# A change to a kernel

A Trainium2 kernel in raw Bass. Each change is traced through the code before it is run; then its result is given, and at the end why.

## The inputs

From the reference program:

~~~python
D_MODEL = 1024
BATCH = 1
SEQ = 256
DEPTH = 1
EPS = 1e-6
CONV_WIDTH = 4
N_BRANCHES = 3
GMLP_WIDTH = D_MODEL
GMLP_GROUPS = 8
GMLP_GROUP_DIM = GMLP_WIDTH // GMLP_GROUPS
GMLP_CHUNK = 128
LRU_WIDTH = D_MODEL
LRU_HEADS = 8
LRU_HEAD_DIM = LRU_WIDTH // LRU_HEADS
LRU_C = 8.0
SSD_WIDTH = D_MODEL
SSD_HEAD_DIM = 64
SSD_HEADS = SSD_WIDTH // SSD_HEAD_DIM
SSD_GROUPS = 4
SSD_HEADS_PER_GROUP = SSD_HEADS // SSD_GROUPS
SSD_STATE = 128
SSD_CHUNK = 128
SSD_CONV_DIM = SSD_WIDTH + 2 * SSD_GROUPS * SSD_STATE
MLP_HIDDEN = 4 * D_MODEL
GMLP_IN = 2 * GMLP_WIDTH
LRU_IN = 2 * LRU_WIDTH
SSD_IN = SSD_WIDTH + SSD_CONV_DIM + SSD_HEADS
GATE_IN = N_BRANCHES * D_MODEL
D_IN = GMLP_IN + LRU_IN + SSD_IN + GATE_IN
SPLIT_POINTS = (GMLP_IN,
                GMLP_IN + LRU_IN,
                GMLP_IN + LRU_IN + SSD_WIDTH,
                GMLP_IN + LRU_IN + SSD_WIDTH + SSD_CONV_DIM,
                GMLP_IN + LRU_IN + SSD_IN)
HEAD_DIM = 64
ATT_HEADS = 8
D_FF = 2816
def setup_inputs(seed=0):
    out = dict(first_inputs(seed))
    for name, value in second_inputs(seed + 1).items():
        if name != "x":
            out[name + "_2"] = value
    return out
def setup_inputs(seed=0):
    import zlib
    import numpy as np
    out = dict(_drawn_inputs(seed))
    spreads = {}
    factors = {'lru_b_r': 8.0,
     'lru_b_i': 6.653,
     'rwkv_w2_2': 2.798,
     'rwkv_k_k_2': 2.768,
     'rwkv_lnx_w_2': 3.679,
     'rwkv_lnx_b_2': 22.2,
     'ffn2_post_g_2': 3.543,
     'attn_out_g_2': 2.824,
     'rwkv_r_k_2': 2.892}
    for name, (base, spread) in spreads.items():
        noise = np.random.default_rng([zlib.crc32(name.encode()), seed]).standard_normal(out[name].shape)
        drawn = base * np.exp(spread * noise) if base else spread * noise
        out[name] = __import__('jax').numpy.asarray(drawn.astype(out[name].dtype))
    for name, factor in factors.items():
        out[name] = (out[name] * factor).astype(out[name].dtype)
    return out
~~~

## The kernel

This version passes the check below. Parts that the changes do not touch are left out, as marked.

~~~python
from contextlib import ExitStack
import numpy as np
import concourse.bass as bass
from concourse import mybir
F32 = mybir.dt.float32
F32R = mybir.dt.float32r
BF16 = mybir.dt.bfloat16
ALU = mybir.AluOpType
ACT = mybir.ActivationFunctionType
AX_X = mybir.AxisListType.X
P = 128
T = 256
D = 1024
KB = D // P
# ... lines 15 to 17 left out
TILE = KB * P
EPS = 1e-6
GN_EPS = 64e-5
SSD_HEADS = 16
# ... lines 22 to 54 left out
def plan():
    segments, start = [], 0
    def seg(name, dram, first, n, operand, kt=KB):
# ... lines 58 to 64 left out
    seg("xb", "w_in", 16, 8, "hn")
# ... lines 66 to 101 left out
def tiles(eng, n, peel=False, unroll=False):
    if unroll:
# ... lines 104 to 117 left out
        yield i, i % RING, i // RING
def at(eng, i, size=1):
    return bass.ds(i * size, size)
class Steps:
    def __init__(self, eng, sem):
        self.eng, self.sem, self.n = eng, sem, 0
    def do(self, ins):
        ins.then_inc(self.sem, 1)
        self.n += 1
    def settle(self, back=0):
        self.eng.wait_ge(self.sem, self.n - back)
SMALL_EVENTS = (
    "x_in consts_in late_in lru_w_in step_v step_a sq rms_mm rms_sqrt hi_ready lo_ready tiles_used evacuated "
    "act_out op_ready zeroed ssd_silu conv_done rs_col_mm dt_mm rs_ready sp_z sp_exp sp_ln sp_u adt acs_mm acs "
    "ds_exp xs_tr xs_ev b_tr b_ev cb_mm cbm xdec st_mm st_ev rb_mm e_min e_exp ex_exp mt ce y_mm y_ev "
    "yz gn_sq gn_mm gn_sqrt gn_done "
    "v_sum_mm v_cent v_sq v_var_mm v_sqrt v_scaled v_norm v_tr v_ev gws mix_mm mix_ev "
    "merged lru_conv ri_mm ri_sig lru_at lru_q lru_sqrt lru_done ssd_done "
    "hid_t hid_w "
    "x_final "
    "rope_in att_in rwkv_in masks_in shifted lora_in w_mm w_sig a_mm a_sig g_mm g_ev kk_sq kk_mm kk_sqrt "
    "lw_scan l_ex ex_exp2 n_exp p_exp bonus_in bonus_mm rope_mm rope_ev "
    "vt_tr vt_ev s_mm s_ev s_red s_exp p_tr p_ev o_mm o_sq o_sqrt o_fin o_tr "
    "v_tok_mm v_tok_ev kka cb_made cbaq_made y_att_ev prod_mm la_ev nt_ev qb_ev ac_ev qc_ev nt_in ct_ev bt_ev tc_first "
    "ttc_first u_mm u_ev t_mm t_ev tt_mm tt_ev bonus_ev y_taken "
    "x_mm x_ev sa_mm sa_ev yy_mm ss_mm ss_ev y_sq y_sqrt y_norm y_fm out_done"
).split()
def allocate(nc, ctx):
    k = Kit()
    k.nc = nc
    def sb(name, shape, dtype=F32):
        return ctx.enter_context(nc.sbuf_tensor(name, shape, dtype))
    k.raw = sb("raw_ring", [P, RING, TILE])
    k.whi = sb("weight_hi", [P, RING, TILE], F32R)
    k.wlo = sb("weight_lo", [P, RING, TILE], F32R)
    k.x = sb("x_stream", [P, KB, T])
    k.cols = sb("cols", [P, NCOLS])
    k.ones = sb("ones", [P, P])
    k.ident = sb("ident", [P, P])
    k.tri = sb("tri", [P, P])
    k.blk = sb("block_ones", [P, P])
    k.rs = sb("rs", [P, T])
    k.sd = sb("sd", [P, T])
    k.eps = sb("eps", [P, 2])
    k.rv = sb("rv", [P, T])
    k.wdt = sb("dt_weight", [P, KB, 16])
    k.wdt_hi = sb("dt_weight_hi", [P, KB, 16], F32R)
    k.wdt_lo = sb("dt_weight_lo", [P, KB, 16], F32R)
    k.pre = sb("pre", [P, RING, T])
    k.small = sb("small", [P, 640])
    arena_floats = 22592
    arena_at = -(-nc.sbuf_base // 32) * 32
    k.arena = sb("arena", [P, arena_floats + 6 * KB * T])
    k.operand = {}
    for n, name in enumerate(("A", "B0", "B1")):
        off = arena_at + 4 * (arena_floats + 2 * n * KB * T)
        k.operand[name] = [
            nc.alloc_sbuf_tensor_at(f"operand_{name}_{part}", [P, KB, T], F32R, offset=off + 4 * h * KB * T)
# ... lines 176 to 182 stand in the diff
    k.s = {name: ctx.enter_context(nc.semaphore(name)) for name in SMALL_EVENTS}
    k.segs = {g.name: g for g in plan()}
    k.total = sum(g.n for g in k.segs.values())
    k.made, n = {}, 0
    for name, blocks, buf in OPERANDS:
        k.made[name] = Operand(n, blocks, k.operand[buf])
        n += blocks
    last_use = {}
    for name, _, buf in OPERANDS:
        k.made[name].free = last_use.get(buf, 0)
        last_use[buf] = max([g.start + g.n for g in k.segs.values() if g.operand == name], default=0)
    k.act_before, k.act_after, n = {}, {}, 0
    for name, blocks in ACT_SEGMENTS:
        k.act_before[name], n = n, n + blocks
        k.act_after[name] = n
    def region(start, blocks, width=T):
        return k.arena[:, start:start + blocks * width].rearrange("p (b t) -> p b t", b=blocks)
    pad = T + 3
# ... lines 201 to 207 stand in the diff
    k.v = region(10288, 8)
    k.u = region(12336, 8)
    k.xb_pad = region(2048, 8, pad)
    k.gt = region(14384, 8)
    k.g = region(16432, 8)
    k.mt = region(16432, 2)
    k.ex = region(16432 + 512, 2, P)
    k.ce = region(16432 + 768, 2, P)
    k.gn_sq = k.gt
    k.vt = region(4144, NCH, D)
    k.m = region(18480, 8)
    k.cbm = region(18480, NCH * GROUPS, P)
    k.bt = k.arena[:, 18480 + 1024:18480 + 1536]
    k.e = region(18480 + 1536, 2)
    k.gn_rs = k.arena[:, 18480:18480 + 512]
    k.gmix = k.arena[:, 18480 + 512:18480 + 1024]
    k.gn_sd = region(18480 + 1024, 2, 512)
    k.wr = region(20528, 8, P)
    k.wi = region(21552, 8, P)
    k.gws = region(20528, 8, P)
    k.bs = region(21552, 8, P)
    k.xb = k.v
    k.r = region(4144, 8)
    k.i = region(4144 + 2048, 8)
    k.a = region(0, 8)
    k.t = region(2048, 8)
    k.sq0 = k.v
    k.sq = k.g
    k.f = k.z
    k.hid = k.v
    k.sg = k.u
    k.stack = sb("stacked_identity", [P, RC])
    k.us = region(0, 15)
    k.upad = region(3840, 15, T + 2)
    k.qkv = region(7712, 12)
    k.gout = region(3072, 4)
    k.lw = region(4096, 8)
    k.kk = region(6144, 4)
    k.reset = k.arena[:, 20000:21024]
    k.bv = region(1024, 4)
    k.y_att = region(10784, 4)
    k.ia = region(11808, 8)
    k.lc = region(13856, 8)
    k.lx = region(15904, 8)
    k.en = region(17952, 8)
    k.kd = region(20000, 8)
    tail = arena_floats
    k.cbaq = k.arena[:, tail + 4096:tail + 12288].rearrange("p (w d b t) -> p w d b t", w=4, d=2, b=AB)
    k.att_v = region(tail, NCH, 512)
    k.att_s = region(tail + 1024, 2, 512)
    k.att_p = region(tail + 2048, 2, 512)
    k.att_o = region(tail + 3072, NCH, 512)
    k.att_mask = region(22048, 2)
    units = lambda start: region(start, 8, RC)
    k.vtok = k.arena[:, 4096:5120].rearrange("p (c b v) -> p c b v", b=AB, c=NRC)
    k.masks = k.arena[:, 5120:6144]
    k.levels = k.masks.rearrange("p (d m t) -> p d m t", d=2, m=8)
    k.nt, k.tc, k.uc = ([units(7680 + 1536 * lane + 512 * n) for lane in range(2)] for n in range(3))
# ... lines 266 to 268 left out
    k.ysq = k.arena[:, 2560:3072].rearrange("p (c b v) -> p c b v", b=AB, c=2)
# ... lines 270 to 272 left out
    k.lora = k.arena[:, tail + 10240:tail + 11776].rearrange("p (w n) -> p w n", w=3)
# ... lines 274 to 292 left out
        self.acs = s[:, 416:448]
# ... lines 294 to 300 left out
def sync_program(k, sp, a, out):
    for seg in k.segs.values():
# ... lines 303 to 314 left out
def gpsimd_program(k, pool):
# ... lines 316 to 321 left out
    before_rwkv = k.segs["out_2"].start + RING - 1
# ... lines 323 to 330 left out
def dense(k, pe, name, peel=False, unroll=False, after=None):
    seg = k.segs[name]
    op = k.made[seg.operand]
    mm = k.nc.tensor.matmul
    for i, j, _ in tiles(pe, seg.n, peel or seg.start == 0, unroll):
        slot = (seg.start + j) % RING
        pe.wait_ge(k.s["lo_ready"], i + (seg.start + 1))
        if seg.start or not isinstance(i, int) or i >= RING:
            pe.wait_ge(k.s["evacuated"], i + (seg.start - RING + 1))
        w_hi, w_lo, ps = k.whi[:, slot, :], k.wlo[:, slot, :], k.slots[slot][:, 0:T]
        for b in range(seg.kt):
            if j == 0:
                pe.wait_ge(k.s["op_ready"], op.base + b + 1)
            n = slice(b * P, (b + 1) * P)
            mm(ps, w_hi[:, n], op.hi[:, b, :], start=b == 0, stop=False)
            mm(ps, w_hi[:, n], op.lo[:, b, :], start=False, stop=False)
            last = mm(ps, w_lo[:, n], op.hi[:, b, :], start=False, stop=b == seg.kt - 1)
        last.then_inc(k.s["tiles_used"], 1)
        if after and isinstance(i, int):
            after(i)
def column_sums(k, src, blocks, bank, weights=None):
    for b in range(blocks):
        last = k.nc.tensor.matmul(bank, (weights or k.ones)[:], src[:, b, :], start=b == 0, stop=b == blocks - 1)
    return last
def tensor_program(k, pe):
    s, mm, c = k.s, k.nc.tensor.matmul, Small(k)
    pe.wait_ge(s["consts_in"], 16 * CONST_DMAS)
    norms = [0]
    def rms_sum(norm, b, src):
        pe.wait_ge(s["sq"], KB * norm + b + 1)
        last = mm(k.bank[0][:, 0:T], k.ones[:], src[:, b, :], start=b == 0, stop=b == KB - 1)
        if b == KB - 1:
            last.then_inc(s["rms_mm"], 1)
    def sums_behind_first(name, src):
        norm = norms[0]
        norms[0] += 1
        def after(i):
            if i == 0:
                for b in range(KB):
                    rms_sum(norm, b, src)
        dense(k, pe, name, peel=True, after=after)
    def sums_of_outputs(name):
        norm = norms[0]
        norms[0] += 1
        dense(k, pe, name, unroll=True, after=lambda i: rms_sum(norm, i - 2, k.sq) if i >= 2 else None)
        for b in (KB - 2, KB - 1):
            rms_sum(norm, b, k.sq)
    sums_behind_first("xbc", k.sq0)
    dense(k, pe, "z")
    for ch in range(NCH):
        last = mm(k.bank[1][:, ch:ch + 1], k.rs[:, ch * P:(ch + 1) * P], k.ident[:, 0:1], start=True, stop=True)
    last.then_inc(s["rs_col_mm"], 1)
    op = k.made["hn"]
    for ch in range(NCH):
        tok = slice(ch * P, (ch + 1) * P)
        for b in range(KB):
            ps = k.bank[2][:, ch * 16:ch * 16 + 16]
            mm(ps, op.hi[:, b, tok], k.wdt_hi[:, b, :], start=b == 0, stop=False)
            mm(ps, op.lo[:, b, tok], k.wdt_hi[:, b, :], start=False, stop=False)
            last = mm(ps, op.hi[:, b, tok], k.wdt_lo[:, b, :], start=False, stop=b == KB - 1)
    last.then_inc(s["dt_mm"], 1)
    dense(k, pe, "v")
    dense(k, pe, "u")
    pe.wait_ge(s["adt"], 1)
    mm(k.bank[1][:, 0:32], k.tri[:], c.adt, start=True, stop=True)
    mm(k.bank[1][:, 32:64], k.ones[:], c.adt, start=True, stop=True).then_inc(s["acs_mm"], 1)
    pe.wait_ge(s["ssd_silu"], 4)
    for n in range(4):
        ch, half = n // 2, n % 2
        if n >= 2:
            pe.wait_ge(s["xs_ev"], n - 1)
        for b in range(4):
            last = k.nc.tensor.transpose(k.bank[2 + n % 2][:, b * P:(b + 1) * P],
                                         k.xc[:, half * 4 + b, ch * P:(ch + 1) * P], k.ident[:])
        last.then_inc(s["xs_tr"], 1)
    pe.wait_ge(s["xs_ev"], 3)
    for g in range(GROUPS):
        last = k.nc.tensor.transpose(k.bank[2][:, g * P:(g + 1) * P], k.xc[:, 8 + g, 0:P], k.ident[:])
    last.then_inc(s["b_tr"], 1)
    for ch in range(NCH):
        if ch == 0:
            pe.wait_ge(s["xs_ev"], 4)
        else:
            pe.wait_ge(s["b_ev"], 1)
        for g in range(GROUPS):
            tok = slice(ch * P, (ch + 1) * P)
            last = mm(k.bank[3 - ch][:, g * P:(g + 1) * P], k.xc[:, 8 + g, tok], k.xc[:, 12 + g, tok],
                      start=True, stop=True)
        last.then_inc(s["cb_mm"], 1)
    pe.wait_ge(s["xdec"], 1)
    pe.wait_ge(s["acs"], 1)
    for half in range(2):
        if half == 1:
            pe.wait_ge(s["cbm"], 2)
        for g in range(2):
            gg = half * 2 + g
            last = mm(k.bank[(1, 2)[half]][:, g * 256:(g + 1) * 256], k.bt[:, gg * P:(gg + 1) * P],
                      k.xdec[:, gg * 256:(gg + 1) * 256], start=True, stop=True)
# ... lines 429 to 446 stand in the diff
        y = k.bank[2 + b % 2]
        if h % 2 == 0 and b >= 2:
            pe.wait_ge(s["y_ev"], b - 1)
        pe.wait_ge(s["ce"], h + 1)
        mm(y[q:q + 64, 0:P], k.xdt[:, 0, h * 64:h * 64 + 64], k.mt[:, h % 2, 0:P], start=True, stop=True)
# ... lines 452 to 458 stand in the diff
    pe.wait_ge(s["act_out"], k.act_after["v"])
    pe.wait_ge(s["y_ev"], 8)
    column_sums(k, k.v, KB, k.bank[2][:, 0:T]).then_inc(s["v_sum_mm"], 1)
    dense(k, pe, "gt")
    pe.wait_ge(s["v_sq"], 2)
    column_sums(k, k.gm_sq, KB, k.bank[3][:, 0:T]).then_inc(s["v_var_mm"], 1)
    dense(k, pe, "gate_c")
    pe.wait_ge(s["gn_done"], 2)
    pe.wait_ge(s["v_norm"], KB)
    for n in range(4):
        ch, half = n // 2, n % 2
        if n >= 2:
            pe.wait_ge(s["v_ev"], n - 1)
        for b in range(4):
            last = k.nc.tensor.transpose(k.bank[n % 2][:, b * P:(b + 1) * P],
                                         k.v[:, half * 4 + b, ch * P:(ch + 1) * P], k.ident[:])
        last.then_inc(s["v_tr"], 1)
    pe.wait_ge(s["gws"], 1)
    pe.wait_ge(s["v_ev"], 4)
    for n in range(4):
        if n >= 2:
            pe.wait_ge(s["mix_ev"], n - 1)
        for g in (2 * n, 2 * n + 1):
            for ch in range(NCH):
                last = mm(k.bank[n % 2][:, (g % 2) * T + ch * P:(g % 2) * T + (ch + 1) * P],
                          k.vt[:, ch, g * P:(g + 1) * P], k.gws[:, g, :], start=True, stop=True)
        last.then_inc(s["mix_mm"], 1)
    dense(k, pe, "branch_c")
    pe.wait_ge(s["lru_w_in"], 32)
    pe.wait_ge(s["lru_conv"], 2)
    for b in range(KB):
        if b >= 2:
            pe.wait_ge(s["ri_sig"], 2 * (b - 1))
        mm(k.bank[2 + b % 2][:, 0:T], k.wr[:, b, :], k.xb[:, b, :], start=True, stop=True)
        mm(k.bank[2 + b % 2][:, T:512], k.wi[:, b, :], k.xb[:, b, :], start=True, stop=True).then_inc(s["ri_mm"], 1)
    dense(k, pe, "gate_a")
    dense(k, pe, "branch_a")
    dense(k, pe, "gate_b")
    dense(k, pe, "branch_b")
    sums_of_outputs("out")
    for c1 in range(UP_CHUNKS):
        dense(k, pe, f"mlp_up{c1}")
        if c1:
            dense(k, pe, f"mlp_down{c1 - 1}")
    sums_of_outputs(f"mlp_down{UP_CHUNKS - 1}")
    def ffn(kind):
        sums_behind_first(f"{kind}_up0", k.sq)
        for c1 in range(1, len(FF2_CHUNKS)):
            dense(k, pe, f"{kind}_up{c1}")
            dense(k, pe, f"{kind}_down{c1 - 1}")
        sums_of_outputs(f"{kind}_down{len(FF2_CHUNKS) - 1}")
    ffn("ffn1")
    sums_behind_first("rwkv_in", k.sq)
    def lora(which, src, banks, half=None):
        rows = slice(0, P) if half is None else slice(64 * half, 64 * half + 64)
        for b in range(AB):
            last = mm(banks[b // 2][:, (b % 2) * T:(b % 2 + 1) * T], k.lora[rows, which, b * P:(b + 1) * P],
# ... lines 516 to 522 left out
    dense(k, pe, "qkv")
# ... lines 524 to 527 left out
    pe.wait_ge(s["evacuated"], k.segs["qkv"].start + 12)
    for b in range(8):
        last = mm(k.slots[b // 2][:, (b % 2) * T:(b % 2 + 1) * T], k.pre[:, 2, 0:P], k.qkv[:, b, :],
# ... lines 531 to 536 left out
    s4 = k.slots
    def by_head(out, lhs, rhs, start=True, stop=True):
        for rows in (slice(0, HD), slice(HD, P)):
            last = mm(out[rows], lhs[rows], rhs[rows], start=start, stop=stop)
        return last
    pe.wait_ge(s["rope_ev"], 4)
    for ch in range(NCH):
        for b in range(AB):
            last = k.nc.tensor.transpose(k.slots[ch][:, b * P:(b + 1) * P],
                                         k.qkv[:, 8 + b, ch * P:(ch + 1) * P], k.ident[:])
        last.then_inc(s["vt_tr"], 1)
    def scores(h):
# ... lines 549 to 551 left out
        for it in range(NCH):
            last = mm(k.slots[2 + h % 2][:, it * T:(it + 1) * T], k.qkv[q:q + 64, h // 2, it * P:(it + 1) * P],
# ... lines 554 to 558 left out
    for h in range(ATT_HEADS + 1):
# ... lines 560 to 570 left out
        if h:
            g = h - 1
            pe.wait_ge(s["p_ev"], g + 1)
            for it in range(NCH):
                for jt in range(NCH):
                    last = mm(k.bank[it][:, g * 64:g * 64 + 64],
# ... lines 577 to 579 left out
        if h == 1:
            pe.wait_ge(s["kk_sq"], 1)
            for b in range(AB):
                last = mm(k.slots[b // 2][:, (b % 2) * T:(b % 2 + 1) * T], k.blk[:], k.en[:, b, :],
# ... lines 584 to 593 left out
        if h == 5:
            pe.wait_ge(s["v_tok_ev"], 2)
            pe.wait_ge(s["bonus_in"], 1)
            for b in range(AB):
                last = mm(s4[b // 2][:, (b % 2) * T:(b % 2 + 1) * T], k.blk[:], k.bonus[:, b, :],
# ... lines 599 to 602 left out
    for b in range(AB):
        for ch in range(NCH):
            last = k.nc.tensor.transpose(k.slots[b // 2][:, (b % 2) * T + ch * P:(b % 2) * T + (ch + 1) * P],
# ... lines 606 to 619 left out
    def heads(bank, u, lhs, rhs, start=True, stop=True, shared=False):
        for rows in (slice(0, HD), slice(HD, P)):
            last = mm(bank[rows, u * RC:(u + 1) * RC], lhs[rows], rhs[rows], start=start, stop=stop,
# ... lines 623 to 653 left out
        bank = k.lane[j % 2][1]
# ... lines 655 to 752 left out
def vector_evacuate(k, v, name, write, first=0, last=None):
    seg = k.segs[name]
    last = seg.n if last is None else last
    for i, j, q in tiles(v, last - first):
        slot = (seg.start + first + j) % RING
        v.wait_ge(k.s["tiles_used"], i + (seg.start + first + 1))
        write(i + first, i + (seg.start + first), j, q, k.slots[slot][:, 0:T])
def vector_to_scalar(k, v, name, first=0, last=None):
    base = k.act_before[name]
    def write(i, t, j, q, product):
        if base or not isinstance(i, int) or i >= RING:
            v.wait_ge(k.s["act_out"], i + (base - RING + 1))
        k.nc.vector.tensor_tensor(k.pre[:, (base + first + j) % RING, :], product, k.rs[:],
                                  ALU.mult).then_inc(k.s["evacuated"], 1)
    vector_evacuate(k, v, name, write, first, last)
# ... lines 768 to 800 left out
def gated_sum(k, v, gate, first=False):
    def write(i, t, j, q, product):
# ... lines 803 to 805 left out
        k.nc.vector.tensor_tensor(m if first else g, product, g, ALU.mult).then_inc(k.s["evacuated"], 1)
        if not first:
            v.wait_ge(k.s["evacuated"], t + 1)
            k.nc.vector.tensor_tensor(m, m, g, ALU.add).then_inc(k.s["merged"], 1)
    return write
def vector_program(k, v):
    s, c, nv = k.s, Small(k), k.nc.vector
# ... lines 813 to 820 left out
    make_operand(k, v, st, "hn", 0, [k.x[:, b, :] for b in range(KB)], lambda b: col(k, "norm_mix_g", b))
# ... lines 822 to 831 left out
    def padded(dst):
        def write(i, t, j, q, product):
            o = dst[:, at(v, i), 3:3 + T].rearrange("p o t -> p (o t)")
            k.nc.vector.tensor_tensor(o, product, k.rs[:], ALU.mult).then_inc(s["evacuated"], 1)
        return write
    vector_evacuate(k, v, "xbc", padded(k.xbc_pad))
    v.wait_ge(s["evacuated"], 16)
# ... lines 839 to 854 left out
    for ch in range(NCH):
        st.do(nv.scalar_tensor_tensor(c.z[:, ch * 16:ch * 16 + 16], k.bank[2][:, ch * 16:ch * 16 + 16],
                                      c.rs_col[:, ch:ch + 1], c.dtb, ALU.mult, ALU.add))
    nv.tensor_scalar(c.z[:, 32:40], k.cols[:, COLS["lru_lambda"]:COLS["lru_lambda"] + 8], -1.0, None,
                     ALU.mult).then_inc(s["sp_z"], 1)
    v.wait_ge(s["sp_z"], 1)
    st.settle()
    v.sem_inc(s["sp_z"], 1)
    vector_to_scalar(k, v, "u", 0, 4)
    v.wait_ge(s["sp_exp"], 1)
    st.do(nv.tensor_scalar(c.u, c.e, 1.0, None, ALU.add))
    st.settle()
    v.sem_inc(s["sp_u"], 1)
    st.do(nv.tensor_scalar(c.um, c.u, 1.0, None, ALU.subtract))
    st.do(nv.reciprocal(c.ru, c.u))
    st.settle(1)
    st.do(nv.tensor_tensor(c.d, c.e, c.um, ALU.subtract))
    st.settle()
    st.do(nv.tensor_tensor(c.d, c.d, c.ru, ALU.mult))
    v.wait_ge(s["sp_ln"], 1)
    st.settle()
    st.do(nv.tensor_tensor(c.ln, c.ln, c.d, ALU.add))
    st.settle()
    st.do(nv.scalar_tensor_tensor(c.sp, c.z, 0.0, c.ln, ALU.max, ALU.add))
    st.settle()
    for ch in range(NCH):
        st.do(nv.scalar_tensor_tensor(c.adt[:, ch * 16:ch * 16 + 16], c.sp[:, ch * 16:ch * 16 + 16], -1.0,
                                      c.ea, ALU.mult, ALU.mult))
    st.do(nv.tensor_scalar(c.nsp8, c.sp[:, 32:40], -8.0, None, ALU.mult))
    st.do(nv.tensor_scalar(c.psp8, c.sp[:, 32:40], 8.0, None, ALU.mult))
    st.settle()
    v.sem_inc(s["adt"], 1)
    vector_to_scalar(k, v, "u", 4, 8)
    v.wait_ge(s["acs_mm"], 1)
    st.do(nv.tensor_copy(c.acs, k.bank[1][:, 0:32]))
    st.settle()
    st.do(nv.tensor_tensor(c.dz, k.bank[1][:, 32:48], c.acs[:, 0:16], ALU.subtract))
    st.settle()
    v.sem_inc(s["acs"], 1)
    for n in range(4):
        ch, half = n // 2, n % 2
        v.wait_ge(s["xs_tr"], n + 1)
        dt = c.sp[:, ch * 16 + half * 8:ch * 16 + half * 8 + 8].unsqueeze(2).to_broadcast([P, 8, 64])
        nv.tensor_tensor(k.xdt[:, ch, half * 512:half * 512 + 512].rearrange("p (h q) -> p h q", h=8),
                         k.bank[2 + n % 2][:].rearrange("p (h q) -> p h q", h=8), dt,
                         ALU.mult).then_inc(s["xs_ev"], 1)
    v.wait_ge(s["xs_ev"], 2)
    v.wait_ge(s["ds_exp"], 1)
    nv.tensor_tensor(k.xdec.rearrange("p (h q) -> p h q", h=16), k.xdt[:, 0, :].rearrange("p (h q) -> p h q", h=16),
                     c.ds.unsqueeze(2).to_broadcast([P, 16, 64]), ALU.mult).then_inc(s["xdec"], 1)
    for ch in range(NCH):
        v.wait_ge(s["cb_mm"], ch + 1)
        nv.tensor_tensor(k.cbm[:, ch * 4:ch * 4 + 4, :], k.bank[3 - ch][:].rearrange("p (g t) -> p g t", g=4),
                         k.tri[:].unsqueeze(1).to_broadcast([P, 4, P]), ALU.mult).then_inc(s["cbm"], 1)
    v.wait_ge(s["cbm"], 2)
    cbm = k.cbm.rearrange("p (c g) t -> p c g t", c=NCH)
    def least(h):
        v.wait_ge(s["rb_mm"], h + 1)
# ... lines 913 to 919 stand in the diff
        v.wait_ge(s["y_mm"], 2 * b + 2)
        nv.scalar_tensor_tensor(k.xc[:, b, :], k.xc[:, b, :], col(k, "ssd_d", b), k.bank[2 + b % 2][:, 0:T],
# ... lines 922 to 927 stand in the diff
            least(h + 1)
        g = h // 4
        v.wait_ge(s["e_exp"], h + 1)
        if h >= 2:
            v.wait_ge(s["y_mm"], h - 1)
        nv.tensor_tensor(k.mt[:, h % 2, :].rearrange("p (c t) -> p c t", c=NCH),
                         k.e[:, h % 2, :].rearrange("p (c t) -> p c t", c=NCH), cbm[:, :, g, :],
                         ALU.mult).then_inc(s["mt"], 1)
        v.wait_ge(s["ex_exp"], h + 1)
        v.wait_ge(s["mt"], h + 1)
# ... lines 938 to 946 stand in the diff
        st.settle()
        for b in range(4 * half, 4 * half + 4):
            g = (b // 2) % 2
            st.do(nv.scalar_tensor_tensor(k.z[:, b, :], k.z[:, b, :], col(k, "ssd_norm_g", b),
                                          k.gn_rs[:, g * T:(g + 1) * T], ALU.mult, ALU.mult))
        st.settle()
        v.sem_inc(s["gn_done"], 1)
        make_operand(k, v, st, "y_c", 4 * half, [k.z[:, b, :] for b in range(4 * half, 4 * half + 4)])
    v.wait_ge(s["v_sum_mm"], 1)
    st.do(nv.tensor_scalar(k.rv[:], k.bank[2][:, 0:T], 1.0 / D, None, ALU.mult))
    st.settle()
    for half in range(2):
        h4 = slice(4 * half, 4 * half + 4)
        nv.tensor_tensor(k.v[:, h4, :], k.v[:, h4, :], k.rv[:].unsqueeze(1).to_broadcast([P, 4, T]),
                         ALU.subtract).then_inc(s["v_cent"], 1)
    group_norm(0)
    vector_to_scalar(k, v, "gt", 0, 4)
    group_norm(1)
    vector_to_scalar(k, v, "gt", 4, 8)
    vector_rms(k, v, st, "v_sqrt", 1, k.rv)
    for b in range(KB):
        nv.scalar_tensor_tensor(k.v[:, b, :], k.v[:, b, :], col(k, "gmlp_ln_g", b), k.rv[:], ALU.mult,
                                ALU.mult).then_inc(s["v_scaled"], 1)
    vector_to_scalar(k, v, "gate_c")
    v.wait_ge(s["late_in"], 64)
    nv.tensor_tensor(k.gws, k.gws, k.tri[:].unsqueeze(1).to_broadcast([P, 8, P]), ALU.mult).then_inc(s["gws"], 1)
    for n in range(4):
        v.wait_ge(s["mix_mm"], n + 1)
        two = slice(2 * n, 2 * n + 2)
        nv.tensor_tensor(k.gmix[:].rearrange("p (g c t) -> p g c t", g=2, c=NCH),
                         k.bank[n % 2][:].rearrange("p (g c t) -> p g c t", g=2, c=NCH),
                         k.bs[:, two, :].unsqueeze(2).to_broadcast([P, 2, NCH, P]), ALU.add).then_inc(s["mix_ev"], 1)
        v.wait_ge(s["mix_ev"], n + 1)
        st.do(nv.tensor_tensor(k.u[:, two, :], k.u[:, two, :], k.gmix[:].rearrange("p (g t) -> p g t", g=2), ALU.mult))
        st.settle()
        make_operand(k, v, st, "y_a", 2 * n, [k.u[:, b, :] for b in (2 * n, 2 * n + 1)])
    v.wait_ge(s["v_ev"], 4)
    for half in range(2):
        conv(k, v, st, k.xb_pad, k.xb, range(4 * half, 4 * half + 4), "lru_conv_w", "lru_conv_b", 8)
        st.settle()
        v.sem_inc(s["lru_conv"], 1)
        vector_evacuate(k, v, "branch_c", gated_sum(k, v, "gate_c", first=True), 4 * half, 4 * half + 4)
    def lru(half):
        h4 = slice(4 * half, 4 * half + 4)
        v.wait_ge(s["lru_at"], 2 * half + 2)
        st.do(nv.tensor_tensor(k.i[:, h4, :], k.i[:, h4, :], k.xb[:, h4, :], ALU.mult))
        st.do(nv.tensor_tensor(k.r[:, h4, :], k.a[:, h4, :], k.a[:, h4, :], ALU.mult))
        st.settle()
        nv.scalar_tensor_tensor(k.t[:, h4, :], k.r[:, h4, :], 1.0, k.t[:, h4, :], ALU.add,
                                ALU.mult).then_inc(s["lru_q"], 1)
        v.wait_ge(s["lru_sqrt"], half + 1)
        st.do(nv.tensor_tensor(k.i[:, h4, :], k.i[:, h4, :], k.t[:, h4, :], ALU.mult))
        st.settle()
        for b in range(4 * half, 4 * half + 4):
            st.do(nv.tensor_tensor_scan(k.r[:, b, :], k.a[:, b, :], k.i[:, b, :], 0.0, ALU.mult, ALU.add))
        st.settle()
        st.do(nv.tensor_tensor(k.gt[:, h4, :], k.gt[:, h4, :], k.r[:, h4, :], ALU.mult))
        st.settle()
# ... lines 1005 to 1007 left out
    vector_evacuate(k, v, "branch_a", gated_sum(k, v, "gate_a"))
    lru(1)
    vector_to_scalar(k, v, "gate_b")
    for half in range(2):
        vector_evacuate(k, v, "branch_b", gated_sum(k, v, "gate_b"), 4 * half, 4 * half + 4)
        v.wait_ge(s["merged"], 4 * half + 4 + 8)
        make_operand(k, v, st, "merged", 4 * half, [k.m[:, b, :] for b in range(4 * half, 4 * half + 4)])
    def add_to(dst, first=False):
        def write(i, t, j, q, product):
# ... lines 1017 to 1021 left out
            ins.then_inc(s["evacuated"], 1)
        return write
    def accumulate(name, dst, first=False):
        if not first:
            v.wait_ge(s["evacuated"], k.segs[name].start)
        vector_evacuate(k, v, name, add_to(dst, first))
        v.wait_ge(s["evacuated"], k.segs[name].start + 8)
    op = k.made["hn_mlp"]
    v.wait_ge(s["tiles_used"], op.free)
    seg = k.segs["out"]
    for b, _, _ in tiles(v, seg.n, unroll=True):
        v.wait_ge(s["tiles_used"], seg.start + b + 1)
        x, hi, gain = k.x[:, b, :], op.hi[:, b, :], col(k, "norm_mlp_g", b)
        nv.tensor_tensor(x, k.slots[(seg.start + b) % RING][:, 0:T], x, ALU.add).then_inc(s["evacuated"], 1)
        v.wait_ge(s["evacuated"], seg.start + b + 1)
# ... lines 1037 to 1049 left out
    def mlp_up(chunk):
        op, base = k.made[f"mlp_hid{chunk}"], hid_done[0]
        v.wait_ge(s["tiles_used"], op.free)
        def write(i, t, j, q, product):
            nv.tensor_tensor(k.pre[:, j, :], product, k.rs[:], ALU.mult).then_inc(s["evacuated"], 1)
            v.wait_ge(s["evacuated"], t + 1)
# ... lines 1056 to 1058 left out
        vector_evacuate(k, v, f"mlp_up{chunk}", write)
# ... lines 1060 to 1067 left out
    def renew(src, gain, factor, operand=None, operand_gain=None):
        rms()
        base = renewed[0]
        if operand:
            op = k.made[operand]
            v.wait_ge(s["tiles_used"], op.free)
            renewed[0] += KB
        issued = lambda b: 0 <= b < KB
        for b in range(KB + 3):
# ... lines 1077 to 1103 left out
    def ffn_up(kind, chunk):
# ... lines 1105 to 1107 left out
        def write(i, t, j, q, product):
            e = q * 2 + j // 2
            if j % 2 == 0:
                if not isinstance(i, int) or i >= RING:
                    v.wait_ge(s["act_out"], e + (act - 1))
                nv.tensor_tensor(k.pre[:, j, :], product, k.rs[:], ALU.mult).then_inc(s["evacuated"], 1)
                return
            nv.tensor_tensor(k.pre[:, j, :], product, k.rs[:], ALU.mult).then_inc(s["evacuated"], 1)
            v.wait_ge(s["evacuated"], t + 1)
# ... lines 1117 to 1119 left out
        vector_evacuate(k, v, f"{kind}_up{chunk}", write)
# ... lines 1121 to 1140 left out
    def plain(dst, offset=0):
        def write(i, t, j, q, product):
            o = dst[:, at(v, i), offset:offset + T].rearrange("p o t -> p (o t)")
            nv.tensor_tensor(o, product, k.rs[:], ALU.mult).then_inc(s["evacuated"], 1)
        return write
    vector_evacuate(k, v, "rwkv_in", plain(k.upad, 1))
    v.wait_ge(s["evacuated"], k.segs["rwkv_in"].start + 15)
# ... lines 1148 to 1158 left out
    vector_evacuate(k, v, "qkv", plain(k.qkv), 0, 4)
    shift((4, 5, 6, 7))
    vector_evacuate(k, v, "qkv", plain(k.qkv), 4, 8)
    shift((0, 1, 2, 3))
    vector_evacuate(k, v, "qkv", plain(k.qkv), 8, 12)
# ... lines 1164 to 1215 left out
    def bonus_values():
        v.wait_ge(s["bonus_mm"], 1)
        for n in range(2):
            nv.tensor_tensor(k.bv[:, 2 * n:2 * n + 2, :], k.slots[n][:].rearrange("p (b t) -> p b t", b=2),
# ... lines 1220 to 1242 left out
    for n in range(4):
# ... lines 1244 to 1246 left out
        st.do(nv.tensor_tensor(o, k.slots[n][:].rearrange("p (b t) -> p b t", b=2), bc(k.pre[:, 1, :], 2), ALU.mult))
# ... lines 1248 to 1250 left out
    def attention_probabilities(h):
# ... lines 1252 to 1255 left out
        nv.scalar_tensor_tensor(sc, k.slots[2 + h % 2][:], HD ** -0.5, wide(k.att_mask), ALU.mult,
# ... lines 1257 to 1312 left out
    def masked(dst, bank, mask, turned=False):
# ... lines 1314 to 1396 left out
    for b in range(AB):
        last = nv.tensor_scalar(k.y_att[:, b, :], k.slots[b // 2][:, (b % 2) * T:(b % 2 + 1) * T],
# ... lines 1399 to 1437 left out
    for b in range(AB):
        st.do(nv.tensor_scalar(k.yf[:, b, :], k.slots[b // 2][:, (b % 2) * T:(b % 2 + 1) * T],
# ... lines 1440 to 1452 left out
def scalar_segment(k, act, name, work=None, first=0, last=None, every=1, unroll=False):
    seg = k.segs[name]
    last = seg.n if last is None else last
    ahead = RING - 1
    n = last - first
    if seg.start + last + ahead > k.total:
        counted = [(i, i % RING, i // RING) for i in range(n)]
    else:
        counted = tiles(act, n, seg.start + first == 0, unroll)
    for i, j, q in counted:
        t0 = seg.start + first + ahead
        if not isinstance(i, int) or t0 + i < k.total:
            slot = (t0 + j) % RING
            act.wait_ge(k.landed[slot], q * 16 + 16 * ((t0 + j) // RING + 1))
            if seg.start + first or not isinstance(i, int) or i >= 1:
                act.wait_ge(k.s["tiles_used"], i + (t0 - RING + 1))
            k.nc.scalar.activation(k.whi[:, slot, :], k.raw[:, slot, :], ACT.Copy).then_inc(k.s["hi_ready"], 1)
        if work is not None and j % every == 0:
            act.wait_ge(k.s["evacuated"], i + (seg.start + first + 1))
            work(i + first, j, q)
# ... lines 1473 to 1480 left out
            c = COLS[bias[0]] + bias[1]
            ins = k.nc.scalar.activation(o, src, func, bias=k.cols[:, bass.ds(i + c, 1)])
        ins.then_inc(k.s["act_out"], 1)
    return work
def scalar_program(k, act, a):
    s, c, na = k.s, Small(k), k.nc.scalar
    st = Steps(act, s["step_a"])
    f = na.activation
    act.dma_start(k.x[:], a["x"]).then_inc(s["x_in"], 16)
    for dst, name in ((k.cols[:], "cols"), (k.ones[:], "ones"), (k.ident[:], "ident"), (k.tri[:], "tri"),
                      (k.wdt[:], "w_dt"), (Small(k).dtb_alog, "dt_rows")):
        act.dma_start(dst, a[name]).then_inc(s["consts_in"], 16)
    for t in range(RING - 1):
        act.wait_ge(k.landed[t], 16)
        f(k.whi[:, t, :], k.raw[:, t, :], ACT.Copy).then_inc(s["hi_ready"], 1)
    act.wait_ge(s["x_in"], 16)
    norms = [0]
    def root():
        norms[0] += 1
        act.wait_ge(s["rms_mm"], norms[0])
        f(k.sd[:], k.bank[0][:, 0:T], ACT.Sqrt, bias=k.eps[:, 0:1], scale=1.0 / D).then_inc(s["rms_sqrt"], 1)
    def square(sq, src, b):
        f(sq[:, b, :], src[:, b, :], ACT.Square).then_inc(s["sq"], 1)
    act.wait_ge(s["consts_in"], 16 * CONST_DMAS)
    f(c.ea, c.alog, ACT.Exp)
    act.wait_ge(s["zeroed"], 1)
    for b in range(KB):
        square(k.sq0, k.x, b)
    root()
    for dst, name in ((k.gws, "gmlp_w"), (k.bs, "gmlp_b"), (k.blk[:], "blk"), (k.stack[:], "stack")):
        act.dma_start(dst, a[name]).then_inc(s["late_in"], 16)
    scalar_segment(k, act, "xbc")
    def silu(n):
        act.wait_ge(s["conv_done"], n + 1)
        h4 = slice(4 * n, 4 * n + 4)
        f(k.xc[:, h4, :], k.xc[:, h4, :], ACT.Silu).then_inc(s["ssd_silu"], 1)
    for half in range(2):
        silu(half)
        scalar_segment(k, act, "z", scalar_function(k, act, "z", ACT.Silu, k.z), 4 * half, 4 * half + 4)
    for half in range(2):
        silu(2 + half)
        scalar_segment(k, act, "v", scalar_function(k, act, "v", ACT.Gelu_apprx_tanh, k.v), 4 * half, 4 * half + 4)
    act.wait_ge(s["sp_z"], 2)
    st.do(f(c.ab, c.z, ACT.Abs))
    st.settle()
    f(c.e, c.ab, ACT.Exp, scale=-1.0).then_inc(s["sp_exp"], 1)
    scalar_segment(k, act, "u", scalar_function(k, act, "u", ACT.Gelu_apprx_tanh, k.u), 0, 4)
    act.wait_ge(s["sp_u"], 1)
    f(c.ln, c.u, ACT.Ln).then_inc(s["sp_ln"], 1)
    scalar_segment(k, act, "u", scalar_function(k, act, "u", ACT.Gelu_apprx_tanh, k.u), 4, 8)
    act.wait_ge(s["acs"], 1)
    f(c.ds, c.dz, ACT.Exp).then_inc(s["ds_exp"], 1)
    act.wait_ge(s["b_tr"], 1)
    f(k.bt, k.bank[2][:], ACT.Copy).then_inc(s["b_ev"], 1)
    for half in range(2):
        act.wait_ge(s["st_mm"], half + 1)
        f(k.state[:, half * 512:half * 512 + 512], k.bank[(1, 2)[half]][:], ACT.Copy).then_inc(s["st_ev"], 1)
    for h in range(SSD_HEADS):
# ... lines 1539 to 1550 stand in the diff
    for half in range(2):
        h4 = slice(4 * half, 4 * half + 4)
        act.wait_ge(s["v_cent"], half + 1)
        f(k.gm_sq[:, h4, :], k.v[:, h4, :], ACT.Square).then_inc(s["v_sq"], 1)
    scalar_segment(k, act, "gt", scalar_function(k, act, "gt", ACT.Gelu_apprx_tanh, k.gt))
    act.wait_ge(s["v_var_mm"], 1)
    f(k.sd[:], k.bank[3][:, 0:T], ACT.Sqrt, bias=k.eps[:, 0:1], scale=1.0 / D).then_inc(s["v_sqrt"], 1)
    for b in range(KB):
        act.wait_ge(s["v_scaled"], b + 1)
        f(k.v[:, b, :], k.v[:, b, :], ACT.Identity, bias=col(k, "gmlp_ln_b", b)).then_inc(s["v_norm"], 1)
    scalar_segment(k, act, "gate_c", scalar_function(k, act, "gate_c", ACT.Sigmoid, k.g, ("b_gate", 16)))
    for n in range(4):
        act.wait_ge(s["v_tr"], n + 1)
        ch, half = n // 2, n % 2
        f(k.vt[:, ch, half * 512:half * 512 + 512], k.bank[n % 2][:], ACT.Copy).then_inc(s["v_ev"], 1)
    act.wait_ge(s["mix_mm"], 4)
    act.wait_ge(s["mix_ev"], 4)
    act.dma_start(k.wr, a["lru_w_r"]).then_inc(s["lru_w_in"], 16)
    act.dma_start(k.wi, a["lru_w_i"]).then_inc(s["lru_w_in"], 16)
    scalar_segment(k, act, "branch_c")
    for b in range(KB):
        act.wait_ge(s["ri_mm"], b + 1)
        f(k.r[:, b, :], k.bank[2 + b % 2][:, 0:T], ACT.Sigmoid, bias=col(k, "lru_b_r", b)).then_inc(s["ri_sig"], 1)
        f(k.i[:, b, :], k.bank[2 + b % 2][:, T:512], ACT.Sigmoid, bias=col(k, "lru_b_i", b)).then_inc(s["ri_sig"], 1)
    act.wait_ge(s["ri_sig"], 16)
    for half in range(2):
        for b in range(4 * half, 4 * half + 4):
            na_a = f(k.a[:, b, :], k.r[:, b, :], ACT.Exp, scale=c.nsp8[:, b:b + 1])
            na_t = f(k.t[:, b, :], k.r[:, b, :], ACT.Tanh, scale=c.psp8[:, b:b + 1])
        na_a.then_inc(s["lru_at"], 1)
        na_t.then_inc(s["lru_at"], 1)
        scalar_segment(k, act, "gate_a", scalar_function(k, act, "gate_a", ACT.Sigmoid, k.g, ("b_gate", 0)),
                       4 * half, 4 * half + 4)
    def lru_root(half):
        h4 = slice(4 * half, 4 * half + 4)
        act.wait_ge(s["lru_q"], half + 1)
        f(k.t[:, h4, :], k.t[:, h4, :], ACT.Sqrt).then_inc(s["lru_sqrt"], 1)
    lru_root(0)
    scalar_segment(k, act, "branch_a")
    lru_root(1)
    scalar_segment(k, act, "gate_b", scalar_function(k, act, "gate_b", ACT.Sigmoid, k.g, ("b_gate", 8)))
    scalar_segment(k, act, "branch_b")
    finals = [0]
    def squares_of_outputs(name, src):
        scalar_segment(k, act, name, lambda i, j, q: square(k.sq, src, i), unroll=True)
        root()
    squares_of_outputs("out", k.x)
    def norm_of_stream():
        for b in range(KB):
            finals[0] += 1
            act.wait_ge(s["x_final"], finals[0])
            square(k.sq, k.x, b)
        root()
    for chunk in range(UP_CHUNKS):
        scalar_segment(k, act, f"mlp_up{chunk}")
        if chunk:
            scalar_segment(k, act, f"mlp_down{chunk - 1}")
    squares_of_outputs(f"mlp_down{UP_CHUNKS - 1}", k.x)
# ... lines 1609 to 1618 left out
    act.wait_ge(s["tiles_used"], k.segs["ffn1_down2"].start + 8)
# ... lines 1620 to 1641 left out
        last = f(k.gout[:, 2 * n:2 * n + 2, :], k.bank[n][:].rearrange("p (b t) -> p b t", b=2), ACT.Copy)
    last.then_inc(s["g_ev"], 1)
    for ch in range(NCH):
        act.wait_ge(s["vt_tr"], ch + 1)
        f(k.att_v[:, ch, :], k.slots[ch][:], ACT.Copy).then_inc(s["vt_ev"], 1)
    sm = k.small
    for h in range(ATT_HEADS):
        act.wait_ge(s["s_red"], h + 1)
        for it in range(NCH):
            x = k.att_s[:, h % 2, it * T:(it + 1) * T]
            last = f(x, x, ACT.Exp, bias=sm[:, 80 + 2 * h + it:81 + 2 * h + it],
                     accum_out=sm[:, 96 + 2 * h + it:97 + 2 * h + it])
        last.then_inc(s["s_exp"], 1)
        if h == 2:
            act.wait_ge(s["kk_mm"], 1)
            for n in range(2):
                last = f(k.en[:, 4 + 2 * n:6 + 2 * n, :], k.slots[n][:].rearrange("p (b t) -> p b t", b=2), ACT.Sqrt)
# ... lines 1659 to 1662 left out
        if h == 5:
            act.wait_ge(s["v_tok_mm"], 1)
            for n in range(2):
                f(k.vtok[:, 2 * n:2 * n + 2].rearrange("p c b v -> p (c b v)"), k.slots[n][:],
                  ACT.Copy).then_inc(s["v_tok_ev"], 1)
    act.wait_ge(s["l_ex"], 1)
    f(k.en, k.lc, ACT.Exp, scale=-1.0).then_inc(s["n_exp"], 1)
    f(k.lx, k.lx, ACT.Exp).then_inc(s["ex_exp2"], 1)
    act.wait_ge(s["n_exp"], 1)
    f(k.lc, k.lc, ACT.Exp).then_inc(s["p_exp"], 1)
# ... lines 1673 to 1732 left out
        before = (s < r) if d == 0 else (s > r)
# ... lines 1734 to 1776 left out
def layouts(i):
    w = i["w_in"][0]
    o_z, o_xbc, o_dt = 4096, 5120, 7168
    h = {
        "x": i["x"][0].T.reshape(KB, P, T).transpose(1, 0, 2),
        "w_in": np.concatenate([weight_tiles(w[:, :o_dt]), weight_tiles(w[:, o_dt + 16:])]),
        "w_dt": w[:, o_dt:o_dt + 16].reshape(KB, P, 16).transpose(1, 0, 2),
# ... lines 1784 to 1813 left out
def kernel(**inputs):
# ... lines 1815 to 1819 left out
    out = nc.dram_tensor("out_x", (P, KB, T), F32, kind="ExternalOutput").ap()
# ... lines 1821 to 1823 left out
    return np.ascontiguousarray(y.transpose(1, 0, 2).reshape(D, T).T)[None]
~~~

## The check

Each version is built for the chip and then run in the instruction-level simulator with its race detector on. The run must end, and the outputs must be finite and agree with the reference within bounds. A version can fail by a data race, a semaphore race, a deadlock, NaN or inf, wrong values, a read of memory that it has not written, or a refusal by the build. The simulator fills memory that was never written with NaN and refuses most reads of bytes that still belong to an earlier tile. The race detector takes semaphore waits and drains, with what follows from them, as order. Queue order serves between TensorE's matmuls and transposes, except in the row-tile case below; on another engine it does not order a compute instruction's write after an earlier compute instruction's read, whatever the distance. It also counts as data races, when nothing orders them, two engines on one PSUM bank and 32-partition quadrant, reads included; two matmuls from different row tiles of one tiling mode into one bank and quadrant; and two Pool instructions in which different Q7 cores both read or both write the same 16 partitions, the cores being counted from each operand's start partition. A wait on an engine's compute instruction covers its earlier compute instructions. Most reads of SBUF or PSUM bytes last written under another tensor's name are refused, padding included.

## Change 1, to the kernel above

~~~diff
--- before.py
+++ after.py
@@ -176,7 +176,7 @@
             for h, part in enumerate(("hi", "lo"))]
     k.slots = [ctx.enter_context(nc.psum_tensor(f"product{i}", [P, 512], F32)) for i in range(RING)]
     k.bank = [ctx.enter_context(nc.psum_tensor(f"bank{i}", [P, 512], F32)) for i in range(4)]
-    k.decay_bank = k.bank[0:2] + k.slots[0:2]
+    k.decay_bank = k.bank[0:2]
     k.lane = [k.bank[0:3], k.slots[0:3]]
     k.chain_bank, k.y_bank = k.bank[3], k.slots[3]
     k.landed = [ctx.enter_context(nc.semaphore(f"landed{i}")) for i in range(RING)]
@@ -201,7 +201,7 @@
     k.xbc_pad = region(0, 16, pad)
     k.xdt = region(0, NCH, D)
     k.xdec = k.arena[:, 2048:3072]
-    k.state = k.arena[:, 3072:4096]
+    k.state = k.arena[:, arena_floats + 2 * KB * T:arena_floats + 2 * KB * T + D]
     k.gm_sq = region(0, 8)
     k.xc = region(4144, 16)
     k.z = region(8240, 8)
@@ -429,18 +429,15 @@
         last.then_inc(s["st_mm"], 1)
     pe.wait_ge(s["st_ev"], 2)
     def rb(h):
-        if h >= 4:
-            pe.wait_ge(s["e_min"], h - 3)
-            pe.wait_ge(s["ex_exp"], h - 3)
+        if h >= 2:
+            pe.wait_ge(s["e_min"], h - 1)
+            pe.wait_ge(s["ex_exp"], h - 1)
         for ch in range(NCH):
-            last = mm(k.decay_bank[h % 4][:, ch * P:(ch + 1) * P],
+            last = mm(k.decay_bank[h % 2][:, ch * P:(ch + 1) * P],
                       c.adt[:, ch * 16 + h:ch * 16 + h + 1].to_broadcast([P, P]), k.tri[:],
                       start=True, stop=True)
         last.then_inc(s["rb_mm"], 1)
-    pe.wait_ge(s["evacuated"], k.segs["u"].start + 8)
-    rb(0)
-    rb(1)
-    for h in range(SSD_HEADS):
+    def head(h):
         if h + 2 < SSD_HEADS:
             rb(h + 2)
         b, q = h // 2, 64 * (h % 2)
@@ -452,7 +449,12 @@
         mm(y[q:q + 64, P:T], k.xdt[:, 1, h * 64:h * 64 + 64], k.mt[:, h % 2, P:T], start=True, stop=False)
         mm(y[q:q + 64, P:T], k.state[:, h * 64:h * 64 + 64], k.ce[:, h % 2, :], start=False,
            stop=True).then_inc(s["y_mm"], 1)
-    dense(k, pe, "xb")
+    def two_heads(i):
+        head(2 * i)
+        head(2 * i + 1)
+    rb(0)
+    rb(1)
+    dense(k, pe, "xb", after=two_heads)
     for g in range(GROUPS):
         pe.wait_ge(s["gn_sq"], g + 1)
         column_sums(k, k.gn_sq[:, 2 * g:2 * g + 2, :], 2, k.bank[g // 2][:, (g % 2) * T:(g % 2 + 1) * T]).then_inc(s["gn_mm"], 1)
@@ -913,7 +915,7 @@
         if h >= 2:
             v.wait_ge(s["e_exp"], h - 1)
         for ch in range(NCH):
-            last = nv.tensor_scalar(k.e[:, h % 2, ch * P:(ch + 1) * P], k.decay_bank[h % 4][:, ch * P:(ch + 1) * P],
+            last = nv.tensor_scalar(k.e[:, h % 2, ch * P:(ch + 1) * P], k.decay_bank[h % 2][:, ch * P:(ch + 1) * P],
                                     c.acs[:, ch * 16 + h:ch * 16 + h + 1], 0.0, ALU.subtract, ALU.min)
         last.then_inc(s["e_min"], 1)
     def y_out(b):
@@ -922,6 +924,7 @@
                                 ALU.mult, ALU.add).then_inc(s["y_ev"], 1)
         v.wait_ge(s["y_ev"], b + 1)
         nv.tensor_tensor(k.z[:, b, :], k.z[:, b, :], k.xc[:, b, :], ALU.mult).then_inc(s["yz"], 1)
+    nv.memset(k.xb_pad[:, :, 0:3], 0.0)
     least(0)
     for h in range(SSD_HEADS):
         if h + 1 < SSD_HEADS:
@@ -938,9 +941,9 @@
         nv.tensor_tensor(k.ce[:, h % 2, :], k.xc[:, 12 + g, P:T], k.ex[:, h % 2, :], ALU.mult).then_inc(s["ce"], 1)
         if h % 2 == 1 and h >= 3:
             y_out(h // 2 - 1)
+        if h % 2 == 1:
+            vector_evacuate(k, v, "xb", padded(k.xb_pad), h // 2, h // 2 + 1)
     y_out(7)
-    nv.memset(k.xb_pad[:, :, 0:3], 0.0)
-    vector_evacuate(k, v, "xb", padded(k.xb_pad))
     def group_norm(half):
         v.wait_ge(s["gn_sqrt"], half + 1)
         st.do(nv.reciprocal(k.gn_rs[:], k.gn_sd[:, half, :]))
@@ -1539,12 +1542,13 @@
         act.wait_ge(s["e_min"], h + 1)
         if h >= 2:
             act.wait_ge(s["ce"], h - 1)
-        f(k.ex[:, h % 2, :], k.decay_bank[h % 4][:, P:T], ACT.Exp).then_inc(s["ex_exp"], 1)
+        f(k.ex[:, h % 2, :], k.decay_bank[h % 2][:, P:T], ACT.Exp).then_inc(s["ex_exp"], 1)
         f(k.e[:, h % 2, :], k.e[:, h % 2, :], ACT.Exp).then_inc(s["e_exp"], 1)
+        if h % 2 == 1:
+            scalar_segment(k, act, "xb", None, h // 2, h // 2 + 1)
     for g in range(GROUPS):
         act.wait_ge(s["yz"], 2 * g + 2)
         f(k.gn_sq[:, 2 * g:2 * g + 2, :], k.z[:, 2 * g:2 * g + 2, :], ACT.Square).then_inc(s["gn_sq"], 1)
-    scalar_segment(k, act, "xb")
     for half in range(2):
         act.wait_ge(s["gn_mm"], 2 * half + 2)
         f(k.gn_sd[:, half, :], k.bank[half][:], ACT.Sqrt, bias=k.eps[:, 0:1], scale=1.0 / 256).then_inc(s["gn_sqrt"], 1)
~~~

### Trace

**Step 1. The hunks.**
1. `k.decay_bank` shrinks from banks 0, 1 and slots 0, 1 to banks 0, 1.
2. `k.state` moves from arena 3072:4096 to `arena_floats + 2 * KB * T` onward, 1024 floats, the start of the B0 "hi" operand.
3. In `rb(h)` the waits on `e_min` and `ex_exp` start at h >= 2 with value h - 1, and the index is h % 2. The wait on `evacuated` for "u" goes. The head loop becomes `head(h)`.
4. Tensor: `dense(k, pe, "xb", after=two_heads)` is to run heads inside the xb segment.
5. Vector `least` reads `decay_bank[h % 2]`.
6. Vector `memset(k.xb_pad[:, :, 0:3])` moves from after `y_out(7)` to before `least(0)`.
7. Vector evacuates xb tile h // 2 after each odd head.
8. Scalar reads `decay_bank[h % 2]` and runs xb's segment one tile per odd head; the later whole segment goes.

**Step 2. The decay banks.** Head h writes bank h % 2. `rb(2)` waits `e_min` >= 1 and `ex_exp` >= 1, so Vector's `least(0)` and Scalar's Exp of head 0 have read bank 0. `rb(9)` waits for 8 of each, which covers heads 0..7, head 7 being the last reader of bank 1. `rb(15)` waits 14, covering head 13. For `rb(0)` and `rb(1)`, bank 1 held the state product of half 0, and `pe.wait_ge(s["st_ev"], 2)` covers its copy. Bank 1's acs columns were read before `acs`, which PE has waited for. Two banks suffice for the values.

The dropped wait on u's evacuation protected slots 0 and 1. The decay no longer uses them, and `dense` waits on `evacuated` for its own slot.

**Step 3. The state's new bytes.** Scalar writes `k.state` under the arena's name and PE reads it under the same name. Old occupant: an operand in B0, if one is live. The `OPERANDS` table is left out, so whether "hn" lies in B0 cannot be read here. The next writer that could meet it on the printed path is `make_operand(... "y_c" ...)`, which Vector issues after `y_out(7)`. That call waits `y_mm` >= 16, so every state read is over. No printed line shows a fault here.

**Step 4. Which bytes does the early memset write?** `xb_pad` is `region(2048, 8, pad)` with pad = 259. Block b begins at 2048 + 259b: 2048, 2307, 2566, 2825, 3084, 3343, 3602, 3861. Three columns are written at each.

`k.xdec` is `k.arena[:, 2048:3072]`. Blocks 0 to 3 fall inside it: 2048:2051, 2307:2310, 2566:2569, 2825:2828. Blocks 4 to 7 fall in the old state's bytes, which hunk 2 freed. `xdt` ends at 2048 and is untouched. So the state was moved out of the pad's way, but xdec remains under it.

**Step 5. Who reads xdec, and when?** PE computes the states:
`last = mm(k.bank[(1, 2)[half]][...], k.bt[...], k.xdec[:, gg * 256:(gg + 1) * 256], ...)`.
- half 0, gg = 0: arena 2048:2304, which holds 2048:2051.
- half 0, gg = 1: arena 2304:2560, which holds 2307:2310.
- half 1, gg = 2: arena 2560:2816, which holds 2566:2569.
- half 1, gg = 3: arena 2816:3072, which holds 2825:2828.

All four reads meet a memset range.

**Step 6. Is there an order between them?** PE waits `xdec` >= 1 and `acs` >= 1 before half 0, then `cbm` >= 2 before half 1, then increments `st_mm`. Vector, in issue order: the xdec product, the two cbm products, `v.wait_ge(s["cbm"], 2)`, the definitions of `least` and `y_out` (which issue nothing), the memset, then `least(0)`.

Vector's last waits on PE before the memset are `cb_mm` >= 1 and 2. Those increments come before the state matmuls in PE's queue, so they say nothing of them. The first wait that would cover the state matmuls is `rb_mm` >= 1 inside `least(0)`, since PE issues `rb(0)` only after `st_ev` >= 2. It stands after the memset.

For half 1, the same event `cbm` = 2 releases both PE's matmuls and Vector's memset. Neither waits on the other. The Trainium skill's architecture overview states that engines run in parallel and synchronize only through semaphores, so this is an unordered write against reads of the same SBUF bytes. In the old place the memset followed `y_out(7)`, far beyond `st_mm`. The relation is a race on every schedule, and if the memset lands first the state products take zeros in those columns.

**Step 7. Evacuation of xb into the pad.** Tile 0 writes 2051:2307 after `tiles_used` for xb's first tile. That tile follows `st_ev` in PE's queue, so the xdec reads are complete. Only the memset is exposed.

**Step 8. Does the interleaving itself progress?** `after` fires only under `if after and isinstance(i, int)`. The call passes neither `peel` nor `unroll`. `sums_of_outputs`, which needs eight integer trips, passes `unroll=True`; the "out" tiles in Vector do likewise. The body of `tiles` is left out, so whether eight plain trips give integers is not shown.

If they are registers, `two_heads` is never called, `rb_mm` stays at 2, and Vector's `least(2)` at h = 1 waits for 3 for ever. That would be a hang, later in the run than the memset.

If they are integers: after tile 0 heads 0 and 1 run; Vector evacuates tile 0 after head 1. Tile 4 needs that evacuation, which needs only heads 0 and 1 and `least(2)`; `rb(2)` is issued in head 0, so the count arrives. Scalar's tile segment i waits `tiles_used` up to start + i, already posted by tile i - 1. That order turns over without a cycle.

**Step 9. The y banks.** Heads 0 and 1 write bank 2, heads 2 and 3 bank 3; b >= 2 waits `y_ev` >= b - 1. Bank 2's earlier state product is covered by `st_ev` >= 2. Nothing new.

**Step 10. Weighing.** The memset against the xdec reads is certain from printed lines and stands before any head runs. The possible hang rests on an unseen helper and would come afterwards. The forecast is a data race in SBUF between Vector's pad memset and PE's state matmuls.

Verdict before the run: it fails with a data race (chance of passing: 4 in 100).

### Result

The version failed with a data race.

~~~text
RaceCondition: Single-core race (core 0)
WRITE(arena) without proper synchronization with prior op READ(arena) which is PE instruction #1049, but this WRITE is only synchronized with PE instructions through #1048.
Prior Instruction I-8082 :  PE Matmult wait:S[acs]>=1 out=[dt.float32@bank1_set:[[512, 128], [1, 256]]] in=[dt.float32@arena_set+2048:[[34880, 128], [1, 256]], dt.float32@arena_set+19504:[[34880, 128], [1, 128]]] start_tensor_calc=True stop_tensor_calc=True tile_size=(128, 128) tile_position=(0, 0) 
Current Instruction I-4119 : DVE Memset wait:S[cbm]>=2 out=[dt.float32@arena_set+2048:[[34880, 128], [259, 8], [1, 3]]] mode=Const constant=0 
~~~

## Trying a fix

Steps 4 to 6 found this race. The DVE memset I-4119, waiting only cbm >= 2, writes three columns of eight 259-float blocks from arena+2048; PE matmult I-8082 (#1049) reads arena+2048, 256 wide. The same reads recur to 3072. `rb_mm` must precede it. Step 8's integer-trip doubt is mended as well.

~~~diff
--- before.py
+++ after.py
@@ -455,5 +455,5 @@
     rb(0)
     rb(1)
-    dense(k, pe, "xb", after=two_heads)
+    dense(k, pe, "xb", unroll=True, after=two_heads)
     for g in range(GROUPS):
         pe.wait_ge(s["gn_sq"], g + 1)
@@ -925,6 +925,6 @@
         v.wait_ge(s["y_ev"], b + 1)
         nv.tensor_tensor(k.z[:, b, :], k.z[:, b, :], k.xc[:, b, :], ALU.mult).then_inc(s["yz"], 1)
+    least(0)
     nv.memset(k.xb_pad[:, :, 0:3], 0.0)
-    least(0)
     for h in range(SSD_HEADS):
         if h + 1 < SSD_HEADS:
~~~

`least(0)` waits for `rb_mm` >= 1, which PE posts after all four state matmuls, so the memset behind it is ordered after every `xdec` read. The pads stay disjoint from the evacuated columns. `unroll=True` likely gives the integer trips that call `two_heads`. What remains is how the left-out body of `tiles` treats segments of one tile, and whether B0 is free while `k.state` lives there; both look likely to hold. Chance of passing: 84 in 100.

The patched version passed the check.

The run confirms that the race is gone, with heads still inside xb's segment and two decay banks; the patched version was not run on a chip. The moved memset cures the fault, using a wait that `least(0)` already has, and gives up no printed overlap. `unroll=True` rests on a guess at the left-out body of `tiles`: no run tested it alone, so its need is not proven.

## Why change 1 failed

The rule that decides the case comes from the code and from the Trainium skill's architecture overview: engines are ordered only through semaphores. In the starting kernel the memset stood after `y_out(7)`, whose `y_mm` >= 16 wait protected it. A chip is exposed as well, since an early memset would put zeros into the `k.xdec` columns that the state products read; whether it would land early is not run.

The trace in hindsight. The forecast was right. Step 6 decided it, on the addresses of steps 4 and 5, and all three hold.

Step 3 left the B0 occupant open because `OPERANDS` is left out; the patched version's pass shows that no checked fault lies there. Step 8's possible hang rested on the unseen body of `tiles`. The patched version passes `unroll=True`, so its pass does not tell whether eight plain trips give integers; whether the failing version would have hung after the race is not run.

To carry over. When a memset of padding is moved earlier over arena bytes shared with another buffer, compute each padded column's address and check that the last use there of the old contents, on any engine, is ordered before the memset by a wait or an explicit drain, or what follows from them, not only that one overlapping buffer was moved away.
